# A change to a kernel

A Trainium2 kernel in raw Bass. Each change is traced through the code before it is run; then its result is given, and at the end why.

## The inputs

From the reference program:

~~~python
D_MODEL = 1024
BATCH = 1
SEQ = 512
DEPTH = 2
DEC_BATCH = 8
DEC_SEQ = 4
PAST_LEN = 2048
PAGE_SIZE = 128
F32 = jnp.float32
BRANCH_WIDTH = D_MODEL // 2
N_BRANCH = 4
A_HEAD_DIM = 64
A_HEADS = BRANCH_WIDTH // A_HEAD_DIM
A_KV_HEADS = A_HEADS // 2
IDX_HEADS = 8
IDX_DIM = 64
TOPK_MAX = 256
Q_BLOCK = 128
R_HEADS = 4
R_DK = BRANCH_WIDTH // R_HEADS
R_DV = BRANCH_WIDTH // R_HEADS
R_CHUNK = 128
ROPE_BASE = 10000.0
H_HEADS = 4
H_DK = 128
H_DV = BRANCH_WIDTH // H_HEADS
H_CHUNK = 64
MIN_FORGET = 1e-30
M_HEAD_DIM = 64
M_HEADS = BRANCH_WIDTH // M_HEAD_DIM
M_INNER = M_HEADS * M_HEAD_DIM
M_GROUPS = 2
M_STATE = 128
M_CONV = 4
M_CHUNK = 128
M_CONV_DIM = M_INNER + 2 * M_GROUPS * M_STATE
D_FF = -(-8 * D_MODEL // (3 * 256)) * 256
RMS_EPS = 1e-6
GN_EPS = 1e-6
MASK_VALUE = -1e30
SPLIT_POINTS = tuple(sum(SPLIT_SIZES[:i + 1]) for i in range(len(SPLIT_SIZES) - 1))
D_IN = sum(SPLIT_SIZES)
kernel_name = 'hybrid_dsa_retnet_hgrn2_mamba2_step'
~~~

The reference program's inputs, by name, type and shape:

~~~text
x_prompt: float32 [1, 512, 1024]
x_sample: float32 [8, 4, 1024]
cache_k: float32 [2, 160, 128, 4, 64]
cache_v: float32 [2, 160, 128, 4, 64]
cache_kidx: float32 [2, 160, 128, 64]
state_ret: float32 [2, 8, 4, 128, 128]
state_hgrn: float32 [2, 8, 4, 128, 128]
state_ssm: float32 [2, 8, 8, 64, 128]
state_conv: float32 [2, 8, 3, 1024]
page_table: int32 [8, 16]
norm1_g: float32 [2, 1024]
w_in: float32 [2, 1024, 11344]
q_norm_g: float32 [2, 64]
k_norm_g: float32 [2, 64]
lb_param: float32 [2, 512]
hgrn_norm_g: float32 [2, 128]
A_log: float32 [2, 8]
dt_bias: float32 [2, 8]
D_skip: float32 [2, 8]
conv_w: float32 [2, 4, 1024]
conv_b: float32 [2, 1024]
ssm_norm_g: float32 [2, 512]
w_branch: float32 [2, 4, 512, 1024]
w_out: float32 [2, 1024, 1024]
norm2_g: float32 [2, 1024]
w_gu: float32 [2, 1024, 5632]
w_down: float32 [2, 2816, 1024]
~~~

## The kernel

This version passes the check below. Parts that the changes do not touch are left out, as marked.

~~~python
from contextlib import ExitStack
import numpy as np
import concourse.bass as bass
from concourse import mybir
ALU = mybir.AluOpType
ACT = mybir.ActivationFunctionType
F32 = mybir.dt.float32
I32 = mybir.dt.int32
AX = mybir.AxisListType.X
P = 128
DM = 1024
SEQ = 512
DEPTH = 2
NB = 8
# ... lines 15 to 17 left out
T = SEQ + NS
PAST = 2048
PAGE = 128
NPG = PAST // PAGE
LK = PAST + NS
KC = DM // P
# ... lines 24 to 66 left out
        block = i // (2 * w)
# ... lines 68 to 109 left out
HALF = T // 2
LAYER_SEMS = ("proj_ready", "taken_act", "taken_dve", "weights_in0", "weights_in1", "down_job_done", "dve_step", "act_step",
              "merged", "spilled0", "spilled1", "spilled2", "spilled3", "ret_stored", "hgrn_stored", "ssm_stored")
def trunk(nc, inp, out):
    es = ExitStack()
    with es:
        sems, stage_sems, stage_stack = {}, {}, [None]
        def S(name):
            if name in LAYER_SEMS:
                if name not in sems:
                    sems[name] = es.enter_context(nc.semaphore(name))
                return sems[name]
            if name not in stage_sems:
                stage_sems[name] = stage_stack[0].enter_context(nc.semaphore(name))
            return stage_sems[name]
# ... lines 125 to 130 left out
                    def _(sp):
                        for sem in stage_sems.values():
                            sp.sem_clear(sem)
                stage_sems.clear()
        def sb(name, n):
            return es.enter_context(nc.sbuf_tensor(name, [P, n], F32))
        def bc(ap, axis, n):
            u = ap.unsqueeze(axis)
            shape = list(u.shape)
            shape[axis] = n
            return u.broadcast_to(shape)
        xT_ = sb("xT", KC * T)
        hT_ = sb("hT", KC * T)
        brT_ = sb("branchT", 16 * T)
# ... lines 145 to 148 left out
        ptab = es.enter_context(nc.sbuf_tensor("ptab", [1, NB * NPG], I32))
        stage = sb("stage", 4 * 512)
        arena = sb("arena", AN)
        spill = nc.dram_tensor("spill", [9, T, 512], F32).ap()
        spill_x = nc.dram_tensor("spill_x", [DM, T], F32).ap()
        spill_dt = nc.dram_tensor("spill_dt", [T, 8], F32).ap()
        ps = [es.enter_context(nc.psum_tensor(f"ps{i}", [P, 512], F32)) for i in range(8)]
# ... lines 156 to 159 left out
        def K(name):
            return cst[:, C[name][0]:C[name][0] + C[name][1]]
        ident, ones, tri, after = K("ident"), K("ones"), K("tri"), K("after")
# ... lines 163 to 167 left out
        class Arena:
            def __init__(self, t, at=0, end=None):
                self.t, self.at, self.end = t, at, end
            def take(self, *dims):
                n = int(np.prod(dims))
                a = self.t[:, self.at:self.at + n]
                self.at += n
                assert self.end is None or self.at <= self.end, self.at
                if len(dims) == 1:
                    return a
                names = "abcd"[:len(dims)]
                return a.rearrange(f"p ({' '.join(names)}) -> p {' '.join(names)}",
                                   **{x: d for x, d in zip(names, dims)})
        pa = Arena(par, 0, 2112)
        g1, g2 = pa.take(KC), pa.take(KC)
# ... lines 183 to 190 left out
            def link(self, eng, ins):
                ins.then_inc(self.sem, 1)
                self.n += 1
                eng.wait_ge(self.sem, self.n)
        vch, ach = Chain("dve_step"), Chain("act_step")
# ... lines 196 to 205 left out
        J = {name: i for i, (name, _, _) in enumerate(jobs)}
# ... lines 207 to 209 left out
        def stream(sp, upto, l):
            for j in range(issued[0], min(upto, len(jobs))):
# ... lines 212 to 217 left out
                dst = slot3(j)
                lay = bass.ds(l, 1)
                if name[:2] == "wb":
                    src = inp["w_branch"][lay, at[0]].rearrange("o (c p) n -> p (o c) n", p=P)[:, :, at[1] * 512:at[1] * 512 + 512]
                    sp.dma_start(dst[:, 0:4, :], src).then_inc(S(f"weights_in{j % 2}"), 16)
                elif name[:2] == "wo":
                    src = inp["w_out"][lay].rearrange("o (c p) n -> p (o c) n", p=P)[:, :, at * 512:at * 512 + 512]
                    sp.dma_start(dst, src).then_inc(S(f"weights_in{j % 2}"), 16)
                elif name[:2] == "gu":
                    src = inp["w_gu"][lay].rearrange("o (c p) (u n) -> p u (o c) n", p=P, u=2)
                    for u in range(2):
                        sp.dma_start(dst[:, :, u * 256:u * 256 + 256],
                                     src[:, u, :, at * 256:at * 256 + 256]).then_inc(S(f"weights_in{j % 2}"), 16)
                elif name[:2] == "dn":
                    n = min(8, FC - 8 * at[1])
                    src = inp["w_down"][lay].rearrange("o (c p) n -> p (o c) n", p=P)[:, at[1] * 8:at[1] * 8 + n, at[0] * 512:at[0] * 512 + 512]
                    sp.dma_start(dst[:, 0:n, :], src).then_inc(S(f"weights_in{j % 2}"), 16)
                else:
                    src = inp["w_in"][lay].rearrange("o (c p) n -> p (o c) n", p=P)[:, :, at:at + w]
                    sp.dma_start(dst[:, :, 0:w], src).then_inc(S(f"weights_in{j % 2}"), 16)
# ... lines 238 to 245 left out
        for name, _, _ in jobs:
# ... lines 247 to 262 left out
        def product(pe, k, c):
            name, natural, at, half, kn, _ = table[k]
            j = J[name]
            if c == 0:
# ... lines 267 to 270 left out
                if k >= 2:
                    sem, n = taken_by(k - 2)
                    pe.wait_ge(S(sem), n)
# ... lines 274 to 278 left out
            else:
                if name[:2] == "wb":
                    src = brT[:, 4 * jobs[j][1][0] + c, half * HALF:half * HALF + HALF]
                elif name[:2] == "wo":
                    src = mg[:, c, half * HALF:half * HALF + HALF]
                else:
                    src = hT[:, c, half * HALF:half * HALF + HALF]
# ... lines 286 to 289 left out
        def take_act(act, k):
# ... lines 291 to 316 left out
            else:
# ... lines 318 to 321 left out
                if name[:3] == "xbc":
                    c = 4 * int(name[3]) + at // P
                    ins = act.activation(st[:, 0:HALF], bank[:, 0:HALF], ACT.Copy)
                    dst, src = (spill_x[c * P:c * P + P, t], st[:, 0:HALF])
                elif name == "dt":
                    ins = act.activation(st[0:m, 0:8], bank[0:m, 0:8], ACT.Copy)
                    dst, src = (spill_dt[t0:t0 + m, :], st[0:m, 0:8])
                else:
                    row = 8 if name == "z" else int(name[1]) + (4 if name[0] == "c" else 0)
                    ins = act.activation(st[0:m, :], bank[0:m, :], ACT.Copy)
                    dst, src = (spill[row, t0:t0 + m, :], st[0:m, :])
# ... lines 333 to 335 left out
                act.dma_start(dst, src).then_inc(S(f"spilled{i}"), 16)
# ... lines 337 to 339 left out
        def take_dve(dve, k):
# ... lines 341 to 346 left out
            if name[:2] == "wb":
# ... lines 348 to 350 left out
                dst = mg[:, db * 4 + at // P, t]
                if n == 0:
                    dve.tensor_tensor(dst, bank[:, 0:HALF], sg[:, at // P, t], ALU.mult).then_inc(S("taken_dve"), 1)
                else:
# ... lines 355 to 357 left out
                    dve.tensor_tensor(dst, dst, tm, ALU.add).then_inc(S("merged"), 1)
                    merges[0] += 1
                    dve.wait_ge(S("merged"), merges[0])
            elif name[:2] == "wo":
                dst = xT[:, jobs[J[name]][1] * 4 + at // P, t]
                dve.tensor_tensor(dst, dst, bank[:, 0:HALF], ALU.add).then_inc(S("taken_dve"), 1)
# ... lines 364 to 379 left out
        def take_to(who, eng, upto):
            for k in range(done[who], upto):
                if who == "act" and (table[k][0][:4] == "gate" or table[k][0][:2] == "gu") and table[k][5] == "act":
                    last = [i for i in range(k) if table[i][5] == "dve" and
                            (table[k][0][:4] == "gate" or table[i][0][:2] == "wo" or table[i][2] - 256 == table[k][2])]
                    if last:
                        eng.wait_ge(S("taken_dve"), taken_by(last[-1])[1])
# ... lines 387 to 393 left out
        class Share:
            def __init__(self, last, weights):
                self.a = {w: starts_at[0] for w in ("pe", "act", "dve")}
                self.a0, self.b = starts_at[0], starts[END[last]]
                self.cum = np.cumsum(weights) / np.sum(weights)
                self.p = {"pe": 0, "act": 0, "dve": 0}
                self.last = last
                starts_at[0] = self.b
            def point(self, who, eng):
                x = self.a0 + int(round((self.b - self.a0) * self.cum[self.p[who]]))
                self.p[who] += 1
                fill_to(who, eng, x)
            def end(self, who, eng):
                assert self.p[who] in (0, len(self.cum)) or who == "dve", (who, self.p[who], len(self.cum))
                finish_to(who, eng, self.last)
        starts_at = [0]
        def prologue():
            ar = Arena(arena, 0, AN)
            xnat = ar.take(5, DM)
            with nc.Block() as block:
                @block.sync
                def _(sp):
                    sp.dma_start(cst[:, :], inp["consts"]).then_inc(S("consts_in"), 16)
                    sp.dma_start(xnat[:, 0:4, :], inp["x_prompt"].rearrange("o (t p) d -> p (o t) d", p=P)).then_inc(S("x_in"), 16)
                    sp.dma_start(xnat[0:NS, 4, :], inp["x_sample"].rearrange("b t d -> (b t) d")).then_inc(S("x_in"), 16)
                    sp.dma_start(ptab[:, :], inp["page_table"].rearrange("(o b) g -> o (b g)", o=1)).then_inc(S("x_in"), 16)
                    sp.dma_start(lbt[:, :], inp["lb_param"].rearrange("(o l) n -> o (l n)", o=1).broadcast_to([P, 2 * 512])).then_inc(S("lb_in"), 16)
                    sp.wait_ge(S("x_in"), 48)
                @block.tensor
                def _(pe):
                    pe.wait_ge(S("consts_in"), 16)
                    pe.wait_ge(S("x_in"), 48)
                    for c in range(KC):
                        if c >= 2:
                            pe.wait_ge(S("x_taken"), c - 1)
                        for tt, (t0, m) in enumerate(tiles):
                            dst = ps[c % 2][:, t0:t0 + m] if m == P else ps[2 + c % 2][:, 0:m]
                            mm = pe.transpose(dst, xnat[0:m, tt, c * P:c * P + P], ident[0:m, 0:m])
                        mm.then_inc(S("x_turned"), 1)
                @block.scalar
                def _(act):
                    for c in range(KC):
                        act.wait_ge(S("x_turned"), c + 1)
                        act.activation(xT[:, c, 0:SEQ], ps[c % 2][:, :], ACT.Copy)
                        act.activation(xT[:, c, SEQ:T], ps[2 + c % 2][:, 0:NS], ACT.Copy).then_inc(S("x_taken"), 1)
                    act.wait_ge(S("lb_shifted"), 1)
                    act.activation(lbt[:, :], lbt[:, :], ACT.Exp).then_inc(S("lb_exp"), 1)
# ... lines 441 to 459 left out
            def _(sp):
                sp.sem_clear(S("dve_step"))
        vch.n = 0
        def rms_stage(gain, uses, l, prologue):
            ar = Arena(arena)
            rstd = ar.take(T)
            with nc.Block() as block:
                @block.sync
                def _(sp):
                    if prologue:
                        lay = bass.ds(l, 1)
# ... lines 471 to 475 left out
                        with nc.allow_non_contiguous_dma(reason="small columns of parameters"):
                            sp.dma_start(g1, col("norm1_g")).then_inc(S("params_in"), 16)
                            sp.dma_start(g2, col("norm2_g")).then_inc(S("params_in"), 16)
                            sp.dma_start(cb, col("conv_b")).then_inc(S("params_in"), 16)
                            for j in range(4):
                                sp.dma_start(cw[:, j, :], inp["conv_w"][lay, j].rearrange("o (c p) -> p (o c)", p=P)).then_inc(S("params_in"), 16)
                        for dst, name in ((gq, "q_norm_g"), (gk, "k_norm_g"), (ghg, "hgrn_norm_g"), (dtb, "dt_bias"),
                                          (alog, "A_log"), (dskip, "D_skip"), (gssm, "ssm_norm_g")):
                            sp.dma_start(dst, row(name)).then_inc(S("params_in"), 16)
# ... lines 485 to 487 left out
                def _(dve):
                    dve.tensor_tensor(hT[:, :, :], xT[:, :, :], xT[:, :, :], ALU.mult).then_inc(S("sq_ready"), 1)
                    dve.wait_ge(S("rstd_ready"), 1)
                    if prologue:
                        dve.wait_ge(S("params_in"), 16 * 14)
                        vch.link(dve, dve.tensor_copy(lb, lbt[:, bass.ds(l * 512, 512)]))
                        vch.link(dve, dve.tensor_scalar(oml, lb, -1.0, 1.0, ALU.mult, ALU.add))
                    for c in range(KC):
                        dve.scalar_tensor_tensor(hT[:, c, :], xT[:, c, :], gain[:, c:c + 1], rstd[:, :], ALU.mult, ALU.mult)
                @block.tensor
                def _(pe):
                    pe.wait_ge(S("sq_ready"), 1)
                    for c in range(KC):
                        pe.matmul(ps[0][:, :], ones, hT[:, c, 0:SEQ], start=(c == 0), stop=(c == KC - 1))
                    for c in range(KC):
                        mm = pe.matmul(ps[1][:, 0:NS], ones, hT[:, c, SEQ:T], start=(c == 0), stop=(c == KC - 1))
                    mm.then_inc(S("sq_summed"), 1)
                @block.scalar
                def _(act):
                    act.wait_ge(S("sq_summed"), 1)
                    act.activation(rstd[:, 0:SEQ], ps[0][:, :], ACT.Ln, bias=eps, scale=1.0 / DM)
                    ach.link(act, act.activation(rstd[:, SEQ:T], ps[1][:, 0:NS], ACT.Ln, bias=eps, scale=1.0 / DM))
                    act.activation(rstd[:, :], rstd[:, :], ACT.Exp, scale=-0.5).then_inc(S("rstd_ready"), 1)
        def stage_a(l):
            lay = bass.ds(l, 1)
# ... lines 513 to 516 left out
            qT = ar.take(4, T)
# ... lines 518 to 528 left out
            with nc.Block() as block:
                @block.sync
                def _(sp):
                    stream(sp, J["ikiw"] + 3, l)
                @block.gpsimd
                def _(pool):
                    for a in (qn, kn, vn, iwn):
                        ins = pool.memset(a[:, 4, :], 1.0)
                    ins = pool.memset(ikd[:, 4, :, :], 1.0)
                    ins.then_inc(S("a_padded"), 1)
                @block.tensor
                def _(pe):
                    finish_to("pe", pe, "ikiw")
                @block.scalar
                def _(act):
                    act.wait_ge(S("a_padded"), 1)
                    keep_at.update(qn=qn, kn=kn, vn=vn, ikd=ikd, iwn=iwn, iqT=iqT)
# ... lines 546 to 551 stand in the diff
                    for a, nh, ss, g, sem in ((qn, 8, ssq, gq, "q"), (kn, 4, ssk, gk, "k")):
                        a2 = a.rearrange("p t (h d) -> p (t h) d", d=64)
                        t2 = tmp.rearrange("p t n -> p (t n)")[:, 0:5 * nh * 64].rearrange("p (g d) -> p g d", d=64)
                        vch.link(dve, dve.tensor_tensor(t2, a2, a2, ALU.mult))
                        dve.tensor_reduce(ss, t2, AX, ALU.add).then_inc(S("qk_sq"), 1)
                        dve.wait_ge(S("qk_rstd"), 1 if sem == "q" else 2)
                        vch.link(dve, dve.tensor_tensor(a2, a2, bc(ss, 2, 64), ALU.mult))
                        dve.tensor_tensor(a2, a2, bc(g, 1, 5 * nh), ALU.mult).then_inc(S(sem + "_normed"), 1)
# ... lines 560 to 563 left out
                @block.scalar
                def _(act):
                    for i, ss in enumerate((ssq, ssk)):
# ... lines 567 to 572 stand in the diff
                            dst = qT[:, g] if g < 4 else k2T[:, g - 4] if g < 8 else ikT
                            act.activation(dst[:, 0:SEQ], ps[g % 2][:, :], ACT.Copy)
                            ins = act.activation(dst[:, SEQ:T], ps[2 + g % 2][:, 0:NS], ACT.Copy)
# ... lines 576 to 583 stand in the diff
                            pe.wait_ge(S("k_doubled"), 2)
                        if g >= 2:
                            pe.wait_ge(S("a_turn_taken"), g - 1)
                        if g == 9:
# ... lines 588 to 593 stand in the diff
                                src = qn[0:m, i, g * P:g * P + P]
                            elif g < 8:
                                src = kdup[0:m, i, g - 4].rearrange("p u d -> p (u d)")
                            else:
                                src = ikd[0:m, i].rearrange("p u d -> p (u d)")
# ... lines 599 to 604 stand in the diff
                        return out[name][lay].rearrange("o b (t p) h d -> p (o b t) (h d)", p=P)
                    sp.wait_ge(S("k_normed"), 1)
                    sp.dma_start(rows("k_prompt"), kn[:, 0:4, :]).then_inc(S("a_stored"), 16)
                    sp.dma_start(rows("v_prompt"), vn[:, 0:4, :]).then_inc(S("a_stored"), 16)
                    sp.dma_start(out["kidx_prompt"][lay].rearrange("o b (t p) d -> p (o b t) d", p=P), ikd[:, 0:4, 0, :]).then_inc(S("a_stored"), 16)
                    sp.dma_start(out["k_sample"][lay].rearrange("o b t h d -> (o b t) (h d)"), kn[0:NS, 4, :]).then_inc(S("a_stored"), 16)
                    sp.dma_start(out["v_sample"][lay].rearrange("o b t h d -> (o b t) (h d)"), vn[0:NS, 4, :]).then_inc(S("a_stored"), 16)
                    sp.dma_start(out["kidx_sample"][lay].rearrange("o b t d -> (o b t) d"), ikd[0:NS, 4, 0, :]).then_inc(S("a_stored"), 16)
                    sp.wait_ge(S("a_stored"), 96)
            ar = Arena(arena, keep + 4 * T, AN)
# ... lines 615 to 617 left out
            St, Pr = ar.take(2, 512), ar.take(2, 512)
            PT = ar.take(2, 512)
            on = ar.take(2, 512)
# ... lines 621 to 627 stand in the diff
                def _(sp):
                    stream(sp, J["r3"] + 3, l)
                @block.tensor
                def _(pe):
                    for i in range(NT):
# ... lines 633 to 643 left out
                        def scores(h):
# ... lines 645 to 650 left out
                            pe.matmul(ps[n % 2][:, 0:L], qT[r:r + 64, h // 2, q0:q0 + P], k2T[r:r + 64, h // 2, 0:L]).then_inc(S("att_scores"), 1)
# ... lines 652 to 682 left out
                def _(act):
                    for i in range(NT):
# ... lines 685 to 693 left out
                        for h in range(8):
# ... lines 695 to 705 left out
                            act.activation(PT[:, n % 2, 0:L], ps[2 + n % 2][:, 0:L], ACT.Copy).then_inc(S("probT_taken"), 1)
# ... lines 707 to 742 left out
        def topk(dve, score, work, bias, m8, k):
# ... lines 744 to 746 left out
            for r in range(k // 8):
                src = score if r == 0 else work
                m = m8[0:score.shape[0], r % 2, :]
                vch.link(dve, dve.max(m, src))
                vch.link(dve, dve.match_replace(work, m, src, TAKEN))
            vch.link(dve, dve.tensor_scalar(bias, work, TAKEN, NEG, ALU.not_equal, ALU.mult))
        def stage_a_sample(l, idx_at, keep, vn, kTs, iwn, qT, ikT, iqT):
            lay = bass.ds(l, 1)
# ... lines 755 to 760 stand in the diff
            kx = ar.take(4, 4, 64)
            ikc = ar.take(2, 512)
            R = ar.take(2, 512)
            WS = ar.take(2, NS)
# ... lines 765 to 771 stand in the diff
                    for s, (g, c, bb) in enumerate(steps):
                        if s == 16:
# ... lines 774 to 783 stand in the diff
                    for g in range(2):
                        mm = pe.matmul(ps[4][:, g * 8:g * 8 + 8], K("rep")[0:NS, g * P:g * P + P], iwn[0:NS, 4, :])
# ... lines 786 to 788 left out
                    def turn(s):
                        pe.wait_ge(S(f"kidx_in{s % 4}"), 64 * (s // 4 + 1))
# ... lines 791 to 801 left out
                    for g in range(2):
                        for c in range(5):
# ... lines 804 to 806 left out
                            for bb in range(4):
# ... lines 808 to 817 left out
                                else:
                                    mm = pe.matmul(ps[2 + u % 2][:, 0:NS], IQP[0:64, 4 * g + bb].rearrange("p a n -> p (a n)"),
                                                   ikT[0:64, SEQ:T], start=(bb == 0), stop=(bb == 3))
                            mm.then_inc(S("sidx_logits"), 1)
                            if u >= 1:
                                weigh(u - 1, NS if (u - 1) % 5 == 4 else 512)
# ... lines 824 to 831 stand in the diff
                            if c < 4:
                                for bb in range(4):
                                    s = u // 5 * 16 + c * 4 + bb
                                    act.wait_ge(S("kidx_turned"), s + 1)
                                    if s >= 2:
                                        q = s - 2
                                        act.wait_ge(S("ikc_used"), q // 4 * 3 + min(q % 4 + 1, 3))
# ... lines 839 to 844 stand in the diff
                            if u >= 2:
                                act.wait_ge(S("sidx_weighed"), u - 1)
                            act.activation(R[:, u % 2, 0:w], ps[2 + u % 2][:, 0:w], ACT.Relu, scale=0.125).then_inc(S("sidx_relu"), 1)
                    share.point("act", act)
                    share.end("act", act)
                @block.vector
                def _(dve):
# ... lines 852 to 855 left out
                    bb = K("bb").rearrange("p (a b) -> p a b", a=4)
                    for b in range(NB):
                        ins = dve.tensor_tensor(IQP[0:64, b], bc(iqh[0:64, b].rearrange("p h t -> p (h t)"), 1, 4),
                                                bc(bb[0:64, b % 4], 2, 32), ALU.mult)
                    ins.then_inc(S("iq_padded"), 1)
                    dve.wait_ge(S("w_spread"), 1)
                    for g in range(2):
                        vch.link(dve, dve.tensor_tensor(w8[:, g, :], ps[4][:, g * 8:g * 8 + 8], K("hsel"), ALU.mult))
# ... lines 864 to 870 stand in the diff
                        if u < 5:
                            dve.tensor_copy(dst, ps[4 + u % 2][0:NS, 0:w]).then_inc(S("sidx_taken"), 1)
                        else:
                            dve.wait_ge(S("sidx_taken"), u - 4)
                            dve.tensor_tensor(dst, dst, ps[4 + u % 2][0:NS, 0:w], ALU.add).then_inc(S("sidx_taken"), 1)
                    dve.wait_ge(S("sidx_taken"), 10)
                    vch.link(dve, dve.tensor_tensor(score[0:NS, PAST:LK], score[0:NS, PAST:LK], K("neg_s")[0:NS], ALU.add))
# ... lines 878 to 930 stand in the diff
                        for c in range(5):
                            u = g * 10 + c
# ... lines 933 to 935 left out
                            for bb in range(4):
# ... lines 937 to 943 left out
                                for j in range(2):
                                    rhs = KT[:, s % 2, j, :] if c < 4 else kTs[:, j, :]
                                    mm = pe.matmul(ps[4 + u % 2][:, 0:w], QP[:, b, j].rearrange("p a n -> p (a n)"), rhs,
                                                   start=(bb == 0 and j == 0), stop=False)
                                if c < 4:
# ... lines 949 to 954 stand in the diff
                            pe.wait_ge(S("sprobs_ready"), g + 1)
                            for x in range(4 if qd < 4 else 1):
                                kt = qd * 4 + x
                                m = P if kt < 16 else NS
                                mm = pe.transpose(ps[4 + u % 2][0:m, x * P:x * P + P], St[:, kt * P:kt * P + m], ident)
                            mm.then_inc(S("sa_ready"), 1)
                        pe.wait_ge(S("sa_taken"), g * 10 + 10)
                        for bb in range(4):
# ... lines 963 to 973 stand in the diff
                            pe.matmul(ps[2 + b % 2][0:32, 0:256], PT[0:NS, 16, bb * 32:bb * 32 + 32], vn[0:NS, 4, :],
                                      start=False, stop=True).then_inc(S("sv_done"), 1)
                    pe.wait_ge(S("sv_taken"), NB)
                    for b in range(NB):
                        for j in range(2):
                            mm = pe.transpose(ps[0][:, j * 256 + b * 32:j * 256 + b * 32 + 32], Os[0:32, b, j * P:j * P + P], ident[0:32, 0:32])
                    mm.then_inc(S("sv_turned"), 1)
# ... lines 981 to 986 stand in the diff
                            w = 512 if c < 4 else NS
                            if c < 4:
                                for bb in range(4):
                                    s = g * 16 + c * 4 + bb
                                    if s >= 2:
                                        act.wait_ge(S("kt_used"), s - 1)
# ... lines 993 to 1003 stand in the diff
                            u = g * 10 + 5 + qd
                            act.wait_ge(S("sa_ready"), u + 1)
                            if qd < 4:
                                ins = act.activation(PT[:, qd * 4:qd * 4 + 4, :], ps[4 + u % 2][:, :].rearrange("p (a n) -> p a n", a=4), ACT.Copy)
                            else:
# ... lines 1009 to 1033 stand in the diff
                        dve.wait_ge(S("sexp_ready"), g + 1)
                        vch.link(dve, dve.reciprocal(sm[:, 2 + g:3 + g], sm[:, g:g + 1]))
                        dve.tensor_scalar(St[:, :], St[:, :], sm[:, 2 + g:3 + g], None, ALU.mult).then_inc(S("sprobs_ready"), 1)
                    dve.wait_ge(S("sv_turned"), 1)
                    for h in range(8):
                        r, j, g2 = (h % 2) * 64, h // 4, (h // 2) % 2
                        src = ps[0][g2 * 64:g2 * 64 + 64, :].rearrange("p (j b h t) -> p j b h t", j=2, b=NB, h=8)[:, j, :, h, :]
                        dve.tensor_copy(brT[r:r + 64, h // 2, SEQ:T].rearrange("p (b t) -> p b t", b=NB), src)
        GAMMA = [1.0 - 2.0 ** (-5 - h) for h in range(4)]
        def stage_linear(l, kind):
            lay = bass.ds(l, 1)
# ... lines 1045 to 1054 left out
            qT, kT, A = sc.take(4 * P), sc.take(4 * P), sc.take(4 * P)
# ... lines 1056 to 1073 left out
            with nc.Block() as block:
                @block.tensor
                def _(pe):
                    for i, (t0, m) in enumerate(tiles):
# ... lines 1078 to 1081 left out
                        if not ret:
# ... lines 1083 to 1092 left out
                            for x in range(nlv[i]):
                                n = lv0[i] + x
                                pe.matmul(ps[0][0:m, :], K("lv_sum").rearrange("p (l t) -> p l t", l=7)[0:m, x, 0:m], sf[0:m, :]).then_inc(Z("lv_z"), 1)
# ... lines 1096 to 1109 left out
                        pe.wait_ge(Z("qk_ready" if ret else "weights"), i + 1)
# ... lines 1111 to 1123 left out
                        pe.wait_ge(Z("weights"), i + 1)
# ... lines 1125 to 1157 left out
                def _(act):
                    for i, (t0, m) in enumerate(tiles):
# ... lines 1160 to 1191 left out
                        act.activation(qT[:, 0:4 * m], ps[0][:, 0:4 * m], ACT.Copy).then_inc(Z("turn_taken"), 1)
# ... lines 1193 to 1203 left out
                def _(dve):
                    hv = lambda a, m: a[0:m, :].rearrange("p (h d) -> p h d", h=4)
                    L = vch.link
                    for i, (t0, m) in enumerate(tiles):
                        last = i == 4
                        dve.wait_ge(Z("inputs"), i + 1)
                        if ret:
# ... lines 1211 to 1225 left out
                            dve.tensor_tensor(hv(kd, m), hv(kr, m), bc(K("rk_s" if last else "rk")[0:m], 2, P), ALU.mult).then_inc(Z("qk_ready"), 1)
                            share.point("dve", dve)
                            dve.wait_ge(Z("scores"), i + 1)
                            dve.tensor_tensor(A[0:m, 0:4 * m], ps[2][0:m, 0:4 * m], K("rdec_s" if last else "rdec")[0:m], ALU.mult).then_inc(Z("weights"), 1)
                        else:
# ... lines 1231 to 1251 left out
                            for x in range(nlv[i]):
# ... lines 1253 to 1267 left out
                                else:
                                    ins.then_inc(Z("weights"), 1)
# ... lines 1270 to 1273 left out
                        if last:
                            dve.wait_ge(Z("turn_taken"), i + 1)
                            msk = K("qmask").rearrange("p (b t) -> p b t", b=NB)
                            for h in range(4):
                                if h >= 1:
                                    dve.wait_ge(Z("q_mask_used"), h)
                                dve.tensor_tensor(qm, bc(qT[:, h * NS:h * NS + NS], 1, NB), msk, ALU.mult).then_inc(Z("q_masked"), 1)
                            for h in range(4):
                                if h >= 1:
                                    dve.wait_ge(Z("state_add"), 2 * h)
                                dve.tensor_tensor(Vx[0:NS], bc(v(4)[0:NS, h * P:h * P + P], 1, NB), bc(K("seqhot")[0:NS], 2, P), ALU.mult).then_inc(Z("v_masked"), 1)
# ... lines 1285 to 1331 left out
                def _(sp):
                    for w in range(4):
                        sp.wait_ge(S(f"spilled{w}"), 16 * (5 if ret else 10))
                    for i, (t0, m) in enumerate(tiles):
# ... lines 1336 to 1338 left out
                        if i == 1:
                            name = "state_ret" if ret else "state_hgrn"
                            for b in range(0, NB, 2):
                                sp.dma_start(S0[:, b:b + 2].rearrange("p b h e -> p (b h) e"),
                                             inp[name][lay, b:b + 2].rearrange("o b h d e -> d (o b h) e")).then_inc(Z("state_in"), 16)
# ... lines 1344 to 1347 left out
                    sp.dma_start(out[name + "_prompt"][lay].rearrange("o b h d e -> d (o b h) e"), Sp).then_inc(S("ret_stored"), 16)
# ... lines 1349 to 1351 left out
        def stage_hgrn(l):
            lay = bass.ds(l, 1)
# ... lines 1354 to 1364 left out
            qT, kT0, A, kd = sc.take(4 * P), sc.take(4 * P), sc.take(4 * P), sc.take(512)
# ... lines 1366 to 1373 left out
            weights = [4]
# ... lines 1375 to 1379 left out
            with nc.Block() as block:
# ... lines 1381 to 1534 left out
                def _(dve):
# ... lines 1536 to 1558 left out
                    for i, (t0, m) in enumerate(tiles):
# ... lines 1560 to 1575 left out
                        def level_add(x):
# ... lines 1577 to 1579 left out
                            dst = A if x == 0 else D
# ... lines 1581 to 1672 left out
        def stage_ssm(l):
            lay = bass.ds(l, 1)
# ... lines 1675 to 1691 left out
                def _(pool):
                    pool.memset(raw[:, :, 0:3], 0.0)
                    pool.memset(dt[:, 4, :], 0.0).then_inc(S("d_padded"), 1)
# ... lines 1695 to 1998 left out
                def _(sp):
                    stream(sp, J["wo1"] + 3, l)
                    sp.wait_ge(S("ssm_stored"), 32)
                @block.tensor
                def _(pe):
                    finish_to("pe", pe, "wo1")
                @block.scalar
                def _(act):
                    finish_to("act", act, "wo1")
                @block.vector
                def _(dve):
                    finish_to("dve", dve, "wo1")
        def stage_ff(l):
# ... lines 2012 to 2014 left out
            with nc.Block() as block:
                @block.sync
                def _(sp):
                    stream(sp, len(jobs), l)
                @block.tensor
                def _(pe):
                    finish_to("pe", pe, "gu10")
                    sem, n = taken_by(len(table) - 1)
# ... lines 2023 to 2038 left out
                def _(act):
                    finish_to("act", act, "gu10")
                @block.vector
                def _(dve):
                    finish_to("dve", dve, "gu10")
                    for db in range(2):
                        dve.wait_ge(S("down_job_done"), 3 * (db + 1))
                        for dc in range(4):
                            for half in range(2):
                                x = xT[:, db * 4 + dc, half * HALF:half * HALF + HALF]
                                ins = dve.tensor_tensor(x, x, ps[2 * dc + half][:, 0:HALF], ALU.add)
                            ins.then_inc(S("down_taken"), 1)
# ... lines 2051 to 2061 left out
                def _(sp):
                    for name in LAYER_SEMS:
                        sp.sem_clear(S(name))
# ... lines 2065 to 2069 left out
                def _(pe):
                    for u in range(10):
                        i, half = u // 2, u % 2
                        t0, m = tiles[i]
                        if u >= 2:
                            pe.wait_ge(S("end_taken"), u - 1)
                        for c in range(4):
                            mm = pe.transpose(ps[u % 2][0:m, c * P:c * P + P], xT[:, half * 4 + c, t0:t0 + m], ident)
                        mm.then_inc(S("end_turned"), 1)
                @block.scalar
                def _(act):
                    for u in range(10):
                        i, half = u // 2, u % 2
                        m = tiles[i][1]
                        act.wait_ge(S("end_turned"), u + 1)
                        act.activation(yn[0:m, i, half * 512:half * 512 + 512], ps[u % 2][0:m, :], ACT.Copy).then_inc(S("end_taken"), 1)
                @block.sync
                def _(sp):
                    sp.wait_ge(S("end_taken"), 10)
                    sp.dma_start(out["y_prompt"].rearrange("o (t p) d -> p (o t) d", p=P), yn[:, 0:4, :]).then_inc(S("end_stored"), 16)
                    sp.dma_start(out["y_sample"].rearrange("b t d -> (b t) d"), yn[0:NS, 4, :]).then_inc(S("end_stored"), 16)
                    sp.wait_ge(S("end_stored"), 32)
# ... lines 2092 to 2099 left out
def build(nc, arrays):
    inp = {n: nc.dram_tensor(f"in_{n}", a.shape, mybir.dt.from_np(a.dtype), kind="ExternalInput").ap() for n, a in arrays.items()}
# ... lines 2102 to 2112 left out
~~~

## The check

Each version is built for the chip and then run in the instruction-level simulator with its race detector on. The run must end, and the outputs must be finite and agree with the reference within bounds. A version can fail by a data race, a semaphore race, a deadlock, NaN or inf, wrong values, a read of memory that it has not written, or a refusal by the build. The simulator fills memory that was never written with NaN and refuses most reads of bytes that still belong to an earlier tile. The race detector takes semaphore waits and drains, with what follows from them, as order. Queue order serves between TensorE's matmuls and transposes, except in the row-tile case below; on another engine it does not order a compute instruction's write after an earlier compute instruction's read, whatever the distance. It also counts as data races, when nothing orders them, two engines on one PSUM bank and 32-partition quadrant, reads included; two matmuls from different row tiles of one tiling mode into one bank and quadrant; and two Pool instructions in which different Q7 cores both read or both write the same 16 partitions, the cores being counted from each operand's start partition. A wait on an engine's compute instruction covers its earlier compute instructions. Most reads of SBUF or PSUM bytes last written under another tensor's name are refused, padding included.

## Change 1, to the kernel above

~~~diff
--- before.py
+++ after.py
@@ -546,6 +546,7 @@
                     finish_to("act", act, "ikiw")
             done["dve"] = END["ikiw"]
             starts_at[0] = starts[END["ikiw"]]
+            share = Share("r0", [6, 12] + [1.2] * 10)
             with nc.Block() as block:
                 @block.vector
                 def _(dve):
@@ -567,6 +568,7 @@
                         act.wait_ge(S("qk_sq"), i + 1)
                         ach.link(act, act.activation(ss, ss, ACT.Ln, bias=eps, scale=1.0 / 64))
                         act.activation(ss, ss, ACT.Exp, scale=-0.5).then_inc(S("qk_rstd"), 1)
+                        share.point("act", act)
                     for g in range(10):
                         act.wait_ge(S("a_turned"), g + 1)
                         if g < 9:
@@ -576,8 +578,12 @@
                         else:
                             ins = act.activation(kTs, ps[4][:, 0:2 * NS].rearrange("p (j t) -> p j t", j=2), ACT.Copy)
                         ins.then_inc(S("a_turn_taken"), 1)
+                        share.point("act", act)
+                    share.end("act", act)
                 @block.tensor
                 def _(pe):
+                    share.point("pe", pe)
+                    share.point("pe", pe)
                     pe.wait_ge(S("q_normed"), 1)
                     for g in range(10):
                         if g == 4:
@@ -588,6 +594,7 @@
                             for j in range(2):
                                 mm = pe.transpose(ps[4][:, j * NS:j * NS + NS], kn[0:NS, 4, j * P:j * P + P], ident[0:NS, 0:NS])
                             mm.then_inc(S("a_turned"), 1)
+                            share.point("pe", pe)
                             continue
                         for i, (t0, m) in enumerate(tiles):
                             if g < 4:
@@ -599,6 +606,8 @@
                             dst = ps[g % 2][:, t0:t0 + m] if m == P else ps[2 + g % 2][:, 0:m]
                             mm = pe.transpose(dst, src, ident[0:m, 0:m])
                         mm.then_inc(S("a_turned"), 1)
+                        share.point("pe", pe)
+                    share.end("pe", pe)
                 @block.sync
                 def _(sp):
                     def rows(name):
@@ -621,7 +630,7 @@
             mx, sm = ar.take(2, 8), ar.take(2, 8)
             weights = []
             for i in range(NT):
-                weights += [1] * 8 + [6 * i] + [1] * 16
+                weights += [1] * 8 + [(1, 18, 25, 34)[i]] + [1] * 16
             share = Share("r3", weights)
             with nc.Block() as block:
                 @block.sync
@@ -755,6 +764,9 @@
             ar = Arena(arena, keep, AN)
             bias = ar.take(LK)
             keep2 = ar.at
+            ba = Arena(brT_, 4 * T, 16 * T)
+            QP = ba.take(8, 2, 4, 32)
+            qz = ba.take(2, 8, 8, 4)
             score, work = ar.take(LK), ar.take(LK)
             iqh = ar.take(8, 8, 4)
             IQP = ar.take(8, 4, 32)
@@ -765,7 +777,19 @@
             w8, wcol = ar.take(2, 8), ar.take(2)
             m8 = ar.take(2, 8)
             steps = [(g, c, bb) for g in range(2) for c in range(4) for bb in range(4)]
-            share = Share("z", [1] * 32 + [100])
+            share = Share("z", [1] * 32 + [130])
+            def load_pages(eng, pages, dst, name, b, c, sem):
+                for pg in pages:
+                    at = b * NPG + 4 * c + pg
+                    page = eng.value_load(ptab[0:1, at:at + 1], min_val=0, max_val=inp[name].shape[1] - 1)
+                    if name == "cache_kidx":
+                        src = inp[name][lay, bass.ds(page, 1)].rearrange("o q t d -> (o q t) d")
+                    else:
+                        src = inp[name][lay, bass.ds(page, 1)].rearrange("o q t g d -> (o q t) (g d)")
+                    eng.dma_start(dst[:, pg, :], src).then_inc(S(sem), 16)
+            def load_kidx(eng, pages, s):
+                g, c, bb = steps[s]
+                load_pages(eng, pages, kx[:, s % 4], "cache_kidx", 4 * g + bb, c, f"kidx_in{s % 4}")
             with nc.Block() as block:
                 @block.sync
                 def _(sp):
@@ -774,10 +798,7 @@
                             stream(sp, J["c0"] + 2, l)
                         if s >= 4:
                             sp.wait_ge(S("kidx_turned"), s - 3)
-                        for pg in range(4):
-                            at = (4 * g + bb) * NPG + 4 * c + pg
-                            page = sp.value_load(ptab[0:1, at:at + 1], min_val=0, max_val=inp["cache_kidx"].shape[1] - 1)
-                            sp.dma_start(kx[:, s % 4, pg, :], inp["cache_kidx"][lay, bass.ds(page, 1)].rearrange("o q t d -> (o q t) d")).then_inc(S(f"kidx_in{s % 4}"), 16)
+                        load_kidx(sp, (0, 1), s)
                     stream(sp, J["z"] + 3, l)
                 @block.tensor
                 def _(pe):
@@ -824,8 +845,13 @@
                     weigh(9, NS)
                     share.point("pe", pe)
                     share.end("pe", pe)
+                @block.gpsimd
+                def _(pool):
+                    pool.memset(qz, 0.0).then_inc(S("qz_zero"), 1)
                 @block.scalar
                 def _(act):
+                    for s in range(4):
+                        load_kidx(act, (2, 3), s)
                     for g in range(2):
                         for c in range(5):
                             u = g * 5 + c
@@ -839,6 +865,8 @@
                                         if q % 4 == 3:
                                             act.wait_ge(S("sidx_logits"), q // 16 * 5 + q % 16 // 4 + 1)
                                     act.activation(ikc[0:64, s % 2, :], ps[s % 2][0:64, :], ACT.Copy).then_inc(S("ikc_ready"), 1)
+                                    if s + 4 < len(steps):
+                                        load_kidx(act, (2, 3), s + 4)
                                     share.point("act", act)
                             w = 512 if c < 4 else NS
                             act.wait_ge(S("sidx_logits"), u + 1)
@@ -864,7 +892,16 @@
                         vch.link(dve, dve.tensor_reduce(wcol[:, g:g + 1], w8[:, g, :], AX, ALU.add))
                         ins = dve.tensor_scalar(WS[:, g, :], K("wsel")[:, g * NS:g * NS + NS], wcol[:, g:g + 1], None, ALU.mult)
                     ins.then_inc(S("wsel_ready"), 1)
+                    dve.wait_ge(S("qz_zero"), 1)
+                    for h in range(8):
+                        r, j, g2 = (h % 2) * 64, h // 4, (h // 2) % 2
+                        ins = dve.tensor_copy(qz[g2 * 64:g2 * 64 + 64, j, :, h, :], qT[r:r + 64, h // 2, SEQ:T].rearrange("p (b t) -> p b t", b=NB))
+                    vch.link(dve, ins)
                     for u in range(10):
+                        if u < NB:
+                            for j in range(2):
+                                dve.tensor_tensor(QP[:, u, j], bc(qz[:, j, u].rearrange("p h t -> p (h t)"), 1, 4),
+                                                  bc(bb[:, u % 4], 2, 32), ALU.mult)
                         c, w = u % 5, (512 if u % 5 < 4 else NS)
                         dst = score[0:NS, c * 512:c * 512 + w]
                         dve.wait_ge(S("sidx_weighed"), u + 1)
@@ -878,53 +915,54 @@
                     topk(dve, score[0:NS], work[0:NS], bias[0:NS], m8, TOPK_S)
                     dve.tensor_tensor(bias[0:NS, PAST:LK], bias[0:NS, PAST:LK], K("neg_s")[0:NS], ALU.add)
             ar = Arena(arena, idx_at, keep)
-            kp = ar.take(2, 4, 256)
-            ar = Arena(brT_, 4 * T, 16 * T)
-            QP = ar.take(8, 2, 4, 32)
-            qz = ar.take(2, 8, 8, 4)
-            KT = ar.take(2, 2, 512)
+            pages = [ar.take(4, 256) for _ in range(2)]
+            KT = ba.take(2, 2, 512)
+            pages += [ba.take(4, 256)]
             ar = Arena(arena, keep2, AN)
             St = ar.take(LK)
             Os = ar.take(NB, 256)
             PT = ar.take(17, P)
-            vp = ar.take(2, 4, 256)
             mx, sm = ar.take(2), ar.take(4)
-            def load_pages(sp, dst, name, b, c, sem):
-                for pg in range(4):
-                    at = b * NPG + 4 * c + pg
-                    page = sp.value_load(ptab[0:1, at:at + 1], min_val=0, max_val=inp[name].shape[1] - 1)
-                    sp.dma_start(dst[:, pg, :], inp[name][lay, bass.ds(page, 1)].rearrange("o q t g d -> (o q t) (g d)")).then_inc(S(sem), 16)
-            share = Share("dt", [1] * 64)
+            pages += [ar.take(4, 256) for _ in range(3)]
+            def k_at(s):
+                return s // 16 * 32 + s % 16
+            def v_at(s):
+                return s // 16 * 32 + 16 + s % 16
+            def load_step(eng, which, q):
+                g, x = q // 32, q % 16
+                if q % 32 < 16:
+                    load_pages(eng, which, pages[q % 6], "cache_k", 4 * g + x % 4, x // 4, f"page_in{q % 6}")
+                else:
+                    load_pages(eng, which, pages[q % 6], "cache_v", 4 * g + x // 4, x % 4, f"page_in{q % 6}")
+            def page_used(eng, q):
+                s = 16 * (q // 32) + q % 16
+                if q % 32 < 16:
+                    eng.wait_ge(S("k_turned"), 2 * s + 2)
+                else:
+                    eng.wait_ge(S("v_used"), s + 1)
+            share = Share("dt", [5] + ([0.1] * 16 + [10] + [1.2] * 16) * 2)
             with nc.Block() as block:
                 @block.sync
                 def _(sp):
-                    for g in range(2):
-                        for x in range(16):
-                            s = 16 * g + x
-                            if s >= 2:
-                                sp.wait_ge(S("k_turned"), 2 * s - 2)
-                            load_pages(sp, kp[:, s % 2], "cache_k", 4 * g + x % 4, x // 4, f"kpage_in{s % 2}")
-                        if g == 1:
+                    for q in range(64):
+                        if q == 60:
                             stream(sp, J["dt"] + 1, l)
-                        for s in range(16 * g, 16 * g + 16):
-                            if s >= 2:
-                                sp.wait_ge(S("v_used"), s - 1)
-                            load_pages(sp, vp[:, s % 2], "cache_v", s // 4, s % 4, f"vpage_in{s % 2}")
+                        if q >= 6:
+                            page_used(sp, q - 6)
+                        load_step(sp, (0, 1), q)
                     stream(sp, J["dt"] + 3, l)
-                @block.gpsimd
-                def _(pool):
-                    pool.memset(qz, 0.0).then_inc(S("qz_zero"), 1)
                 @block.tensor
                 def _(pe):
-                    pe.wait_ge(S("q_padded"), 1)
+                    share.point("pe", pe)
                     def turn(s):
-                        pe.wait_ge(S(f"kpage_in{s % 2}"), 64 * (s // 2 + 1))
+                        q = k_at(s)
+                        pe.wait_ge(S(f"page_in{q % 6}"), 64 * (q // 6 + 1))
                         for j in range(2):
                             n = 2 * s + j
                             if n >= 2:
                                 pe.wait_ge(S("kt_ready"), n - 1)
                             for pg in range(4):
-                                mm = pe.transpose(ps[j][:, pg * P:pg * P + P], kp[:, s % 2, pg, j * P:j * P + P], ident)
+                                mm = pe.transpose(ps[j][:, pg * P:pg * P + P], pages[q % 6][:, pg, j * P:j * P + P], ident)
                             mm.then_inc(S("k_turned"), 1)
                     for g in range(2):
                         turn(16 * g)
@@ -949,6 +987,7 @@
                                     mm.then_inc(S("kt_used"), 1)
                             pe.matmul(ps[4 + u % 2][:, 0:w], K("rep")[0:NS, g * P:g * P + P], bias[0:NS, c * 512:c * 512 + w],
                                       start=False, stop=True).then_inc(S("sa_ready"), 1)
+                        share.point("pe", pe)
                         for qd in range(5):
                             u = g * 10 + 5 + qd
                             pe.wait_ge(S("sa_taken"), u - 1)
@@ -963,11 +1002,12 @@
                             b = 4 * g + bb
                             for c in range(4):
                                 sv = b * 4 + c
-                                pe.wait_ge(S(f"vpage_in{sv % 2}"), 64 * (sv // 2 + 1))
+                                q = v_at(sv)
+                                pe.wait_ge(S(f"page_in{q % 6}"), 64 * (q // 6 + 1))
                                 if c == 0 and b >= 2:
                                     pe.wait_ge(S("sv_taken"), b - 1)
                                 for pg in range(4):
-                                    mm = pe.matmul(ps[2 + b % 2][0:32, 0:256], PT[:, c * 4 + pg, bb * 32:bb * 32 + 32], vp[:, sv % 2, pg, :],
+                                    mm = pe.matmul(ps[2 + b % 2][0:32, 0:256], PT[:, c * 4 + pg, bb * 32:bb * 32 + 32], pages[q % 6][:, pg, :],
                                                    start=(c == 0 and pg == 0), stop=False)
                                 mm.then_inc(S("v_used"), 1)
                                 share.point("pe", pe)
@@ -981,6 +1021,9 @@
                     share.end("pe", pe)
                 @block.scalar
                 def _(act):
+                    for q in range(6):
+                        load_step(act, (2, 3), q)
+                    share.point("act", act)
                     for g in range(2):
                         for c in range(5):
                             u = g * 10 + c
@@ -993,11 +1036,13 @@
                                     for j in range(2):
                                         act.wait_ge(S("k_turned"), 2 * s + j + 1)
                                         act.activation(KT[:, s % 2, j, :], ps[j][:, :], ACT.Copy).then_inc(S("kt_ready"), 1)
+                                    load_step(act, (2, 3), k_at(s) + 6)
                                     share.point("act", act)
                             act.wait_ge(S("sa_ready"), u + 1)
                             act.activation(St[:, c * 512:c * 512 + w], ps[4 + u % 2][:, 0:w], ACT.Copy, scale=0.125).then_inc(S("sa_taken"), 1)
                         act.wait_ge(S("smax_ready"), g + 1)
                         act.activation(St[:, :], St[:, :], ACT.Exp, bias=mx[:, g:g + 1], accum_out=sm[:, g:g + 1]).then_inc(S("sexp_ready"), 1)
+                        share.point("act", act)
                         if g == 1:
                             act.wait_ge(S("sv_done"), 4)
                         for qd in range(5):
@@ -1009,25 +1054,18 @@
                                 ins = act.activation(PT[0:NS, 16, :], ps[4 + u % 2][0:NS, 0:P], ACT.Copy)
                             ins.then_inc(S("sa_taken"), 1)
                         for bb in range(4):
+                            b = 4 * g + bb
                             for c in range(4):
                                 share.point("act", act)
-                            b = 4 * g + bb
+                                q = v_at(4 * b + c)
+                                if q + 6 < 64:
+                                    page_used(act, q)
+                                    load_step(act, (2, 3), q + 6)
                             act.wait_ge(S("sv_done"), b + 1)
                             act.activation(Os[0:32, b, :], ps[2 + b % 2][0:32, 0:256], ACT.Copy).then_inc(S("sv_taken"), 1)
                     share.end("act", act)
                 @block.vector
                 def _(dve):
-                    dve.wait_ge(S("qz_zero"), 1)
-                    for h in range(8):
-                        r, j, g2 = (h % 2) * 64, h // 4, (h // 2) % 2
-                        ins = dve.tensor_copy(qz[g2 * 64:g2 * 64 + 64, j, :, h, :], qT[r:r + 64, h // 2, SEQ:T].rearrange("p (b t) -> p b t", b=NB))
-                    vch.link(dve, ins)
-                    bb = K("bb").rearrange("p (a b) -> p a b", a=4)
-                    for b in range(NB):
-                        for j in range(2):
-                            ins = dve.tensor_tensor(QP[:, b, j], bc(qz[:, j, b].rearrange("p h t -> p (h t)"), 1, 4),
-                                                    bc(bb[:, b % 4], 2, 32), ALU.mult)
-                    ins.then_inc(S("q_padded"), 1)
                     for g in range(2):
                         dve.wait_ge(S("sa_taken"), g * 10 + 5)
                         dve.tensor_reduce(mx[:, g:g + 1], St[:, :], AX, ALU.max, negate=True).then_inc(S("smax_ready"), 1)
~~~

### Trace

1. The hunks, in order.
- H1: new `Share("r0", ...)` with 12 weights.
- H2 to H5: `share.point` and `share.end` on act and pe in the norm block. `fill_to` and `finish_to` are left out.
- H6: new attention weights.
- H7: `QP` and `qz` are taken from `brT_` at `4 * T` ahead of the index block.
- H8, H9: `load_pages` and `load_kidx`; sp loads pages (0, 1) of `kx`.
- H10, H11: `qz` memset moved; act loads pages (2, 3) on `kidx_in{s % 4}`.
- H12: the `qz` copies and `QP` products move into the index block on dve.
- H13: `kp` and `vp` become a ring of six `pages`, with `page_in{q % 6}`; `q_padded` is removed; new `Share("dt")`.
- H14 to H18: pe and act points, pe reads from `pages`, act loads pages.
- H18 also: the old dve preparation is removed.

2. Do the point counts meet the assert in `end`? In r0, act has 2 + 10 = 12 and pe has 2 + 9 + 1 = 12. In dt there are 1 + 33·2 = 67 weights. act has 1 + 2·(16 + 1 + 16) = 67. pe has 1 + 2·(1 + 16) printed, plus the turn point at omitted lines 937 to 943; the old total of 64 implies 16 per g there, which gives 67. The counts agree.

3. Does the r0 fill have its weights? The block before it runs `stream(sp, J["ikiw"] + 3, l)`, so the job after `ikiw` is issued. The printed pe and act uses in the norm block are `ps[0]` to `ps[4]`. The product banks are left out. The pe points precede `wait_ge(q_normed)`; act's first point follows the `qk_rstd` increment, so dve is not held by it.

4. Space. With NS = 32 and T = 544, `ba` spans 12·544 = 6528 words. It holds QP 2048, qz 512, KT 2048 and one page buffer 1024, which is 5632. The `idx_at` region holds 2·1024, as `kp` did. The `keep2` region loses `vp` (2048) and gains 3072, a growth of 4 KiB; `AN` is left out, so no total can be formed.

5. Are `brT_` chunks 4 to 15 free during the index block? The second block already placed `QP` and `qz` at these offsets. The only printed `brT` write of this stage is `brT[r:r + 64, h // 2, SEQ:T]`, chunks 0 to 3. `qz` is written in full by the memset before the copies (`qz_zero`), and `vch.link` orders the copies before the products. `QP[:, u, j]` is written for u = 0 to 7. Its reader is in the next block, the same handover on which `bias` relies with no semaphore. `qT` is passed into the function and sits below `keep`. The name `bb` is `K("bb")` in that dve function.

6. The `kx` ring, write after read. Slot `s % 4` is read by `turn(s)`. act waits `kidx_turned >= s + 1` and then loads s + 4, so s = 0 loads step 4 into slot 0 after turn 0 completes, and s = 27 loads step 31. sp waits `kidx_turned >= s - 3` for step s, the same condition.

7. The `kidx_in` counts. Each step adds 32 from sp and 32 from act, and pe waits `64 * (s // 4 + 1)`. Could step s + 4 fill the count early? Both issuers wait on turn s, which follows the pe wait, so only the four DMAs of step s can reach the value. The Trainium skill, DMA: Bandwidth & Descriptors, warns that in-flight DMAs sharing a semaphore fill each other's count; here the wait is for the full sum. The same page lets ACT issue plain DMAs. The first four act loads open the block, as sp's do.

8. The `pages` ring indices. For q < 16, x = q gives b = 4g + x % 4 and c = x // 4, matching the old K order. For q = 16 to 31, b = 4g + x // 4 and c = x % 4; `v_at(sv)` with sv = 4b + c gives x = sv % 16, which matches (sv = 21: q = 53, g = 1, x = 5, b = 5, c = 1). act loads q = 0 to 5, then `k_at(s) + 6` = 6 to 21, then `v_at + 6` = 22 to 37, then 38 to 53, then 54 to 63. Every q is covered once. Slot `q % 6` is used for the (q // 6 + 1)-th time at q, so `64 * (q // 6 + 1)` is exact; q = 63 waits 704 on `page_in3`.

9. Write after read on `pages`. In the K phase act has waited `k_turned >= 2s + 2` at j = 1 before loading into the slot of turn s. In the V phase `page_used` waits `v_used >= s + 1`; q = 16 gives s = 0 and q = 48 gives s = 16. sp applies `page_used(q - 6)`. Both issuers are behind the last read of the slot, which also closes the early-count question.

10. Can the ring deadlock? Turn s needs page q, which act issued after turn s − 6. V step q needs act's load issued at q − 6, after `k_turned` or `v_used` of that step, which pe gives earlier. For bb = 0 act waits `v_used` 1 to 4 and then `sv_done >= 1`. pe at b = 2 waits `sv_taken >= 1`, given by act before its bb = 1 loop. pe at b = 1, c = 2 (q = 22) needs the load from q = 16, already issued. `turn(16)` needs q = 32, loaded at q = 26 in bb = 2. No cycle shows.

11. The moved weight stream. It was issued after the K loads of g = 1 and now comes at q = 60, after sp waits `page_used(53)`, that is `v_used >= 22`. Does pe need those weights sooner? The weights sum to 5 + 2·30.8 = 66.6. The 22nd `v_used` increment precedes that step's point, so pe has filled only to sv = 20: 5 + 30.8 + 1.6 + 10 + 5·1.2 = 53.4, or 80 %. The index block issued `stream(sp, J["z"] + 3, l)`, which covers two jobs after `z`. The job list is left out. The printed names are `xbc0`, `xbc1` (from `4 * int(name[3])` over 1024 rows) and `dt`. If those are the span, `dt` is a narrow natural job of five products of eight matmuls beside 16 products of eight, 40 of 168 steps, which begins at 76 %. Whether `starts` counts so, and whether the share ends at the end of `dt`, is omitted. If pe reached `dt` before sv = 21, it would wait on `weights_in` while sp waited on `v_used`. The old code gives a bound only to 48 of 64 points. This is possible, but the printed lines do not establish it.

12. Removed waits. `q_padded` is replaced by the block end. The removed pool block takes only the memset, which moved. The larger z weight of 130 slows the early fill.

13. New neighbours on dve. The `QP` products write disjoint slices and read `qz` and constants. They sit between `score` updates that keep their `sidx_taken` waits. Both inputs start at partition 0.

14. Weighing. No fault is certain from the printed lines. The riskiest new access is act's DMA into `pages[q % 6]`, closed by `act.wait_ge(S("k_turned"), 2 * s + j + 1)` and `page_used(act, q)`. The open risks, in order, are a deadlock from the late stream at q = 60, the 4 KiB arena growth, and unseen conflicts of the r0 fill with the norm block. The forecast is a pass with modest confidence.

Verdict before the run: it passes the check (chance of passing: 58 in 100).

### Result

The version deadlocked.

~~~text
DeadlockException: Deadlock detected!
simulate(): machine quiescent with 13 timeline(s) still parked — deadlock:
  Core 0: SP waits for PE, PE waits for SP.
  The program has branches, so an instruction said to be still to come may never run.
  Core 0: SP is stuck at I-7591 (TensorLoad, kernel.py:784): v_used (Sem165) is 19 and must be >= 20. PE I-8161 (Matmult, kernel.py:1010) adds 1 on each pass of its loop, and PE is stuck in that loop at I-8627; 31 more instructions would add to it.
  Core 0: PE is stuck at I-8627 (EventSemaphore, just before kernel.py:278): weights_in1 (Sem111) is 112 and must be >= 128. SP I-292 (DMACopy, kernel.py:237) adds 16 on each pass of its loop, and SP is st
~~~

## Trying a fix

Step 11 found it: SP at q = 57 needs `v_used` 20 and has 19, while PE after step 18 needs `weights_in1` 128 and has 112. `if q == 60:` comes too late; 48 restores the old place, after all K loads, before group 1's first V page.

~~~diff
--- before.py
+++ after.py
@@ -946,5 +946,5 @@
                 def _(sp):
                     for q in range(64):
-                        if q == 60:
+                        if q == 48:
                             stream(sp, J["dt"] + 1, l)
                         if q >= 6:
~~~

At q = 48 SP has waited only for K turns, and pages up to 47 are issued, so PE can finish all of group 0 before needing page 48. The slot's earlier job is likely done by then, near 38 % of the fill, while `dt` likely starts near 76 %. The weights thus arrive before V step 18's point. Left are the hidden slot wait in `stream` and a race that the deadlock hid. Chance of passing: 88 in 100.

The patched version passed the check.

The run confirms that the deadlock is gone; the patched version was not run on a chip. The call again sits where PE reaches its last preceding wait before the share point needing the weights. "SP has waited only for K turns" is false: q = 22 to 37 waited for `v_used` 1 to 16. The 38 % and 76 % rest on left-out lines. Given up is the later stream; pages 48 to 59 now follow it.

## Why change 1 failed

The code sets the rule: a stream call must not sit behind a wait that pe meets only after the share point needing those weights. In the original kernel the last wait printed ahead of the call was `k_turned >= 60`. The cycle holds on any schedule, so a chip would hang too (not run); the Trainium skill, Debugging Trainium Hangs, lists unsatisfiable semaphore waits as a cause.

The trace in hindsight. Step 11 reached the cycle and let it go. It closed with "This is possible, but the printed lines do not establish it", and step 14 forecast a pass.

The job table is left out, so certainty was not available. But 80 % exceeds the estimated 76 %, and the passing placement, "48 of 64 points", is 75 % at most. The new placement thus left the only range known to be safe and crossed the step's own estimate, which fits the stop: pe has filled to 74.8 % after V step 17, and the point after step 18, in which it stops, asks for 76.6 %. Step 14 did not weigh this excess against the change.

Step 10's "No cycle shows" covered the page ring only and skipped the waits inside `share.point`. Step 3's "dve is not held by it" is true only for q: act's first point stands before the second `qk_rstd` increment, which dve awaits for k; this did not fail the check.

The other open risks, the 4 KiB arena growth and the r0 fill, stand unchanged in the patched version and did not fail the check.

To carry over. When a weight-stream call is moved later in sp's queue, a wait is added ahead of it or the `Share` weights change, compute the fraction that pe has filled by the last wait ahead of that call and compare it with where the streamed job begins and with the passing placement. If pe reaches the job first, forecast a deadlock.
